# A change to a kernel

A Trainium2 kernel in raw Bass. Each change is traced through the code before it is run; then its result is given, and at the end why.

## The inputs

From the reference program:

~~~python
D_MODEL = 1024
BATCH = 1
SEQ = 512
DEPTH = 1
DEC_BATCH = 8
DEC_SEQ = 1
PAST_LEN = 512
PAGE_SIZE = 128
SSD_HEADS = 16
SSD_HEAD_DIM = 64
SSD_WIDTH = SSD_HEADS * SSD_HEAD_DIM
SSD_GROUPS = 2
SSD_STATE = 128
SSD_CONV = 4
SSD_CONV_DIM = SSD_WIDTH + 2 * SSD_GROUPS * SSD_STATE
SSD_CHUNK = 128
SC_WIDTH = 512
SC_CONV = 3
SB_HEADS = 8
SB_HEAD_DIM = 64
SB_WIDTH = SB_HEADS * SB_HEAD_DIM
SB_BLOCK = 128
SB_BIAS_INIT = -6.0
N_BRANCHES = 3
D_FF = 2816
EPS = 1e-6
IN_SPLITS = (N_BRANCHES * D_MODEL, SSD_WIDTH, SSD_CONV_DIM, SSD_HEADS,
             SC_WIDTH, SC_WIDTH, SC_WIDTH, SB_WIDTH, SB_WIDTH, SB_WIDTH)
IN_COLS = sum(IN_SPLITS)
kernel_name = "hybrid_ssd_shortconv_stickbreaking_macaron_step"
~~~

The reference program's inputs, by name, type and shape:

~~~text
x_prompt: float32 [1, 512, 1024]
x_sample: float32 [8, 1, 1024]
cache_sb_k: float32 [1, 40, 128, 8, 64]
cache_sb_v: float32 [1, 40, 128, 8, 64]
page_table: int32 [8, 4]
state_ssd: float32 [1, 8, 16, 64, 128]
state_ssd_conv: float32 [1, 8, 3, 1536]
state_sc_conv: float32 [1, 8, 2, 512]
ffn1_norm: float32 [1, 1024]
ffn1_w_gate: float32 [1, 1024, 2816]
ffn1_w_up: float32 [1, 1024, 2816]
ffn1_w_down: float32 [1, 2816, 1024]
mix_norm: float32 [1, 1024]
w_in: float32 [1, 1024, 8720]
gate_bias: float32 [1, 3072]
ssd_conv_w: float32 [1, 4, 1536]
ssd_conv_b: float32 [1, 1536]
ssd_dt_bias: float32 [1, 16]
ssd_a_log: float32 [1, 16]
ssd_d: float32 [1, 16]
ssd_norm: float32 [1, 1024]
sc_conv_w: float32 [1, 3, 512]
sb_q_norm: float32 [1, 64]
sb_k_norm: float32 [1, 64]
sb_logit_bias: float32 [1, 8]
w_proj_a: float32 [1, 1024, 1024]
w_proj_b: float32 [1, 512, 1024]
w_proj_c: float32 [1, 512, 1024]
w_out: float32 [1, 1024, 1024]
ffn2_norm: float32 [1, 1024]
ffn2_w_gate: float32 [1, 1024, 2816]
ffn2_w_up: float32 [1, 1024, 2816]
ffn2_w_down: float32 [1, 2816, 1024]
~~~

## The kernel

This version passes the check below. Parts that the changes do not touch are left out, as marked.

~~~python
from contextlib import ExitStack
import concourse.bass as bass
from concourse import mybir
F32 = mybir.dt.float32
F32R = mybir.dt.float32r
I32 = mybir.dt.int32
ALU = mybir.AluOpType
ACT = mybir.ActivationFunctionType
AX_X = mybir.AxisListType.X
ds = bass.ds
P = 128
D = 1024
NP = 512
NS = 8
T = NP + NS
HALF = T // 2
DT = D // P
# ... lines 18 to 20 left out
HD = 64
# ... lines 22 to 25 left out
SSD_T = SSD_HEADS * HD // P
GROUPS = 2
GT = SSD_T // GROUPS
CH = NP // P
# ... lines 30 to 45 left out
GATES = 3 * DT
G_PRE, G_K, G_V, G_POST = 4, NS, NS, 2
# ... lines 48 to 54 left out
U_DT, O_DT = U_FFN1B + 3 * DT, O_FFN1B + DT
U_ATT, O_ATT = U_DT + 1, O_DT + 1
# ... lines 57 to 65 left out
SCORE_AT = [0, 512, 1024, 896]
SCORE_W = [512, 384, 256, 128]
SCORES = 1280
SCORE_PARTS = (slice(896, SCORES), slice(0, 896))
# ... lines 70 to 73 left out
        self.sem, self.n = sem, n
    def now(self, i, k=0):
        return self.n * i + (self.n + k + 1)
    def before(self, i, k=0):
# ... lines 78 to 80 left out
        self.eng, self.sem, self.n, self.step = eng, sem, 0, 0
# ... lines 82 to 90 left out
def build(nc, ins, outs):
    ctx = ExitStack()
    with ctx:
        def sb(name, shape, dt=F32):
            return ctx.enter_context(nc.sbuf_tensor(name, shape, dt))
        def sem(name):
            return ctx.enter_context(nc.semaphore(name))
        ARENA = 128 * 1024
# ... lines 99 to 113 left out
        after = sb("after", [P, P])
# ... lines 115 to 128 left out
        ps = ctx.enter_context(nc.psum_tensor("ps", [P, 8, 512], F32))
# ... lines 130 to 144 left out
        part, _ = plan(ARENA - 4 * T * 40, ("part", [P, DT, T], F32))
# ... lines 146 to 151 left out
        zs, yb, yc, xb, qdec, dt_t, la_t, end_branch = plan(
# ... lines 153 to 155 left out
        qr, kr, vr, qh, kh, v_tok, zb, lg, spl, strict, spl_hi, spl_lo, _ = plan(
# ... lines 157 to 182 left out
        xd, xde, hin, ysq, gbuf, state_0, csb_1, csb_2, at_ = plan(
# ... lines 184 to 187 left out
        b_tok, cbb, scx, sctail, dt_end, at_ = plan(
# ... lines 189 to 225 left out
        acc_read = sem("acc_read")
# ... lines 227 to 245 left out
        def signal(name, n):
            signals.append(Signal(sem(name), n))
            return signals[-1]
# ... lines 249 to 259 left out
        sp_made = signal("sp_made", 4)
        sp_hi_ready = signal("sp_hi_ready", 4)
        sp_ready = signal("sp_ready", 4)
# ... lines 263 to 282 left out
        wd4_ready = signal("wd4_ready", 1)
# ... lines 284 to 286 left out
        pvd_done = signal("pvd_done", SLOTS)
# ... lines 288 to 312 left out
        conv_ready = signal("conv_ready", SLOTS)
        xs_ready = signal("xs_ready", SLOTS)
        xs_turned = signal("xs_turned", 2)
        xd_ready = signal("xd_ready", 2)
        states_ready = signal("states_ready", 2)
        hin_ready = signal("hin_ready", 2)
# ... lines 319 to 321 left out
        seg_ready = signal("seg_ready", 4)
        decay_ready = signal("decay_ready", 4)
        ecs_ready = signal("ecs_ready", 4)
        csc_ready = signal("csc_ready", 4)
        g_ready = signal("g_ready", 4)
        y_summed = signal("y_summed", 2)
        y_ready = signal("y_ready", 2)
# ... lines 329 to 334 stand in the diff
        late_written = [sem("late_written0"), sem("late_written1")]
        ysq_ready = sem("ysq_ready")
        ysum_ready = sem("ysum_ready")
# ... lines 338 to 356 left out
        def round_unit(u0, step, kt):
# ... lines 358 to 361 left out
            nc.scalar.activation(high(u0)[:, 0:kt, :], stage[:, s, 0:kt, :], ACT.Copy).then_inc(hi_ready, 1)
        def rest_unit(u0, step, kt):
            s = u0 % STAGES
            nc.vector.wait_ge(hi_ready, u0 + 1 + step)
            nc.vector.tensor_tensor(low(u0)[:, 0:kt, :], stage[:, s, 0:kt, :], high(u0)[:, 0:kt, :].bitcast(F32),
                                    ALU.subtract).then_inc(unit_split, 1)
        def multiply_unit(u0, step, o0, ostep, kt, rhs, start=True, stop=True, ready=None, span=None):
# ... lines 369 to 371 left out
            if begin == 0:
                if o0 == O_FFN1A + 3:
                    nc.tensor.wait_ge(rms_ready, 1)
                elif start and o0 != O_FFN1A + 2:
                    nc.tensor.wait_ge(acc_read, o0 + 1 + ostep)
                nc.tensor.wait_ge(unit_split, STAGES + u0 + 1 + step)
            for k in range(begin, end):
# ... lines 379 to 381 left out
                for n, (wt, v) in enumerate(((hi_w, hi), (hi_w, lo), (lo_w, hi))):
# ... lines 383 to 390 left out
        def take_gate(u0, o0, g, step=0):
            nc.vector.wait_ge(gate_kept[g % 2], 16 * (g // 2 + 1) + 8 * step)
            wait_unit(nc.vector, u0, step)
            nc.vector.tensor_tensor(halves(evac_buffer(g)[:, :]), acc(o0), halves(rstd[:, :]), ALU.mult
                                    ).then_inc(acc_read, 1)
# ... lines 396 to 399 left out
        def gates_stored(eng, count):
            for b in range(2):
                eng.wait_ge(gate_kept[b], 16 + 8 * count)
        def xg(k):
            return xg_hi[:, k, :], xg_lo[:, k, :]
        def wait_unit(dve, u0, step=0):
            dve.wait_ge(unit_done, SPLITS + u0 + 1 + step)
        def wait_output(eng, o0, step=0):
            eng.wait_ge(acc_read, 2 + o0 + 1 + step)
        def state_ap(dram, t):
            return dram[0, :, 2 * t:2 * t + 2].rearrange("b e p n -> (e p) b n")
        def turned_bank(t):
            return (4, 6)[t % 2]
# ... lines 413 to 422 left out
        def _(sp):
# ... lines 424 to 447 left out
            with sp.Fori(0, SB_T) as t:
                for j in range(8):
                    load_unit(U_ATT + j, 8 * t, w["w_in"][:, :, ds(t * w_in_step[j] + w_in_att[j], P)], DT)
                    if j == 5:
                        sp.wait_ge(qk_normed.sem, qk_normed.now(t, 1))
                        sp.dma_start(outs["k_t"][:, ds(t, 1), :], kh[:, :].unsqueeze(1)).then_inc(kv_written, 16)
                        sp.dma_start(outs["v_t"][:, ds(t, 1), :], vr[:, :].unsqueeze(1)).then_inc(kv_written, 16)
# ... lines 455 to 515 left out
            sp.dma_start(outs["ssd_conv_p"], xb[:, :, NP:NP + 3]).then_inc(out_written, 16)
            sp.dma_start(outs["ssd_conv_s"][:, :, 2, :], xb[:, :, 3 + NP:3 + T]).then_inc(out_written, 16)
# ... lines 518 to 520 left out
            for t in range(SSD_T):
# ... lines 522 to 524 left out
                sp.dma_start(outs["ssd_p"][:, P * t:P * t + P], hin[:, CH, :]).then_inc(hfin_written[0], 16)
# ... lines 526 to 552 left out
        def _(act):
# ... lines 554 to 565 left out
            def inverse_rms(n):
# ... lines 567 to 571 left out
                nc.scalar.activation(rstd[:, :], rstd[:, :], ACT.Exp, scale=-0.5).then_inc(rstd_ready, 1)
            def ffn_a(n, u_a, o_a):
                def turn(a, i):
                    for j in range(4):
# ... lines 576 to 588 left out
                        else:
                            nc.scalar.activation(hid_hi[:, ds(h, 1), :], prod[:, :].unsqueeze(1), ACT.Copy
# ... lines 591 to 611 left out
            round_unit(U_ATT, 0, DT)
            act.wait_ge(consts_set, CONSTS)
            nc.scalar.activation(ones_r[:, :], ones[:, :], ACT.Copy).then_inc(sums_rounded, 1)
            nc.scalar.activation(after_r[:, :], after[:, :], ACT.Copy).then_inc(sums_rounded, 1)
            inverse_rms(1)
            act.wait_ge(landed, 8 * 16)
            with act.Fori(0, SB_T) as t:
                link.loop(t, 2 + 2 * 2 * 2)
                up = 8 * t
                def rms_inverse(k, dst):
                    act.wait_ge(qk_summed.sem, qk_summed.now(t, k))
                    link(nc.scalar.activation(halves(dst), ps[:, 4 + 2 * k:6 + 2 * k, 0:HALF], ACT.Ln,
                                              bias=eps[:, 0:1], scale=1.0 / HD))
                    nc.scalar.activation(dst, dst, ACT.Exp, scale=-0.5).then_inc(qk_root.sem, 1)
                def softplus_log(e):
                    for n, part in enumerate(SCORE_PARTS):
                        act.wait_ge(z_biased.sem, z_biased.now(t, (2 + e, e)[n]))
                        link(nc.scalar.activation(lg[:, e, part], zb[:, e, part], ACT.Abs))
# ... lines 630 to 640 stand in the diff
                round_unit(U_ATT + 1, up, DT)
                round_unit(U_ATT + 2, up, DT)
                wait_output(act, O_ATT, up)
                act.wait_ge(qk_normed.sem, qk_normed.before(t, 1))
                nc.scalar.activation(sq[:, :], qr[:, :], ACT.Square).then_inc(qk_squared.sem, 1)
                round_unit(U_ATT + 3, up, DT)
                wait_output(act, O_ATT + 1, up)
                nc.scalar.activation(prod[:, :], kr[:, :], ACT.Square).then_inc(qk_squared.sem, 1)
                rms_inverse(0, sq[:, :])
                rms_inverse(1, prod[:, :])
# ... lines 651 to 662 stand in the diff
            def pass_gate(g, step=0, first=(U_GATE, O_GATE)):
                round_unit(first[0] + g + 1, step, DT)
                keep_gate(first[1] + g, g, step)
            def round_gate(g):
# ... lines 667 to 670 left out
            nc.scalar.activation(row_e, row_e, ACT.Exp, scale=-1.0).then_inc(prep_a, 1)
# ... lines 672 to 676 left out
            nc.scalar.activation(row_s, row_l, ACT.Exp, scale=-1.0).then_inc(inverse_ready, 1)
# ... lines 678 to 684 left out
            def silu_bc(g, part):
                for k in range(GROUPS):
                    act.wait_ge(bc_conved, GROUPS * g + k + 1)
                    nc.scalar.activation(part[:, k, :], part[:, k, :], ACT.Silu).then_inc(bc_silued, 1)
# ... lines 689 to 700 left out
            link(nc.scalar.activation(lgd[:, :, :, :], lgd[:, :, :, :], ACT.Exp, scale=-1.0))
# ... lines 702 to 704 left out
            nc.scalar.activation(to_end[:, :, :], to_end[:, :, :], ACT.Exp).then_inc(prep_a, 1)
# ... lines 706 to 713 left out
            def decays(t, e):
                h, slot = 2 * t + e, 2 * (t % 2) + e
                act.wait_ge(y_summed.sem, y_summed.now(0, t - 2))
                act.wait_ge(cs_landed[t % 3], 32 * (t // 3 + 1))
                row = csb[t % 3][:, e, :]
                for c in range(CH):
                    last = nc.scalar.activation(gbuf[:, slot, P * c:P * c + P], row[:, P * c:P * c + P],
                                                ACT.Relu, bias=cs_tok[:, c, h:h + 1], scale=-1.0)
                last.then_inc(seg_ready.sem, 1)
                act.wait_ge(seg_ready.sem, seg_ready.now(0, h))
# ... lines 724 to 729 stand in the diff
                nc.scalar.activation(prod[:, NP:T], scprev[:, it, 0, :], ACT.Copy, scale=sc_w[:, 0, it:it + 1]
                                     ).then_inc(first_tap, 1)
            for i in range(NS // SLOTS):
                def silu_x(b):
                    act.wait_ge(conv_ready.sem, conv_ready.now(i, b))
                    nc.scalar.activation(xb[:, ds(SLOTS * i + b, 1), 0:NP], (sq, sumsq)[b % 2][:, 0:NP].unsqueeze(1),
                                         ACT.Silu).then_inc(xs_ready.sem, 1)
                for b in range(SLOTS):
                    g, t = G0_V + b, ds(SLOTS * i + b, 1)
# ... lines 739 to 744 left out
                    nc.scalar.activation(zs[:, t, :], zs[:, t, :], ACT.Silu).then_inc(zs_ready, 1)
                silu_x(SLOTS - 1)
                keep_gate(O_GATE + G0_V + SLOTS - 1, G0_V + SLOTS - 1, SLOTS * i)
            def square_y(t):
                act.wait_ge(y_ready.sem, y_ready.now(0, t))
                if t >= 2:
                    act.wait_ge(ysum_ready, t - 1)
                nc.scalar.activation(ysq[:, t % 2, :], zs[:, t, 0:NP], ACT.Square).then_inc(ysq_ready, 1)
            act.wait_ge(pvd_done.sem, pvd_done.now(NS // SLOTS - 1, SLOTS - 1))
# ... lines 754 to 764 stand in the diff
                    conv_tap(it)
                if t < SSD_T - 1:
                    decays(t + 1, 1)
                if t:
# ... lines 769 to 774 stand in the diff
            round_unit(U_POST + 1, 0, DT)
            act.preload_act_table(ACT.Sigmoid)
            split_y(8, yb[:, :, :], 0, 4)
            square_y(SSD_T - 1)
            round_unit(U_MERGE, 0, DT)
            keep_gate(O_POST, GATES - 2)
            split_y(12, yc[:, :, :], 1, 4)
            keep_gate(O_POST + 1, GATES - 1)
            assert G_POST == 2
# ... lines 784 to 790 left out
            for c in range(DT):
# ... lines 792 to 794 left out
                if c == 0:
                    act.preload_act_table_set("natural_log_exp_and_others")
                    for g in range(GROUPS):
                        act.wait_ge(ysum_spread, g + 1)
                        link(nc.scalar.activation(halves(ysum[:, g, :]), ps[:, 4 + 2 * g:6 + 2 * g, 0:HALF], ACT.Ln,
                                                  bias=eps[:, 0:1], scale=1.0 / (GT * P)))
                        nc.scalar.activation(ysum[:, g, :], ysum[:, g, :], ACT.Exp, scale=-0.5).then_inc(yroot_ready, 1)
                if c in (3, 6):
                    g = c // 3 - 1
                    split_y(GT * g, zs[:, GT * g:GT * g + GT, :], 2 + g, GT)
            for c in range(DT):
# ... lines 806 to 808 left out
                nc.scalar.activation(m_hi[:, c, :], (prod, silu)[c % 2][:, :], ACT.Copy).then_inc(m_hi_ready, 1)
# ... lines 810 to 815 left out
        def _(dve):
            link = Chain(dve, dve_step)
            dve.sem_inc(unit_split, STAGES)
            dve.sem_inc(acc_read, 2)
# ... lines 820 to 822 left out
            nc.vector.memset(blocks[0:HD, 0:HD], 1.0)
            nc.vector.memset(blocks[HD:P, HD:P], 1.0).then_inc(consts_set, 1)
# ... lines 825 to 833 left out
            def scaled(dst, o):
                return nc.vector.tensor_tensor(dst, acc(o), halves(rstd[:, :]), ALU.mult)
            def ffn_a(n, u_a, o_a):
                def turn(a, i):
                    for j in range(4):
# ... lines 839 to 847 left out
                        if j % 2 == 0:
                            wait_unit(dve, u, 4 * i)
                            scaled(halves(silu[:, :]), o).then_inc(acc_read, 1)
                        else:
# ... lines 852 to 854 left out
                            nc.vector.tensor_tensor(halves(prod[:, :]), acc(o), halves(silu[:, :]), ALU.mult
                                                    ).then_inc(acc_read, 1)
# ... lines 857 to 865 left out
            def add_to_x(c, o, factor, n):
                nc.vector.scalar_tensor_tensor(halves(x[:, c, :]), acc(o), factor, halves(x[:, c, :]),
                                               ALU.mult, ALU.add).then_inc(acc_read, 1)
# ... lines 869 to 895 left out
            rest_unit(U_ATT, 0, DT)
# ... lines 897 to 899 left out
            link(nc.vector.tensor_scalar(qk_g[:, 0:1], qk_g[:, 0:1], HD ** -0.5, None, ALU.mult))
            wait_unit(dve, U_DT)
            dve.wait_ge(x_saved, 16 * DT)
            nc.vector.tensor_tensor(halves(dt_t[:, :]), acc(O_DT)[0:SSD_HEADS], halves(rstd[0:SSD_HEADS, :]), ALU.mult
                                    ).then_inc(acc_read, 1)
            nc.vector.memset(xb[:, :, 0:3], 0.0)
            link(nc.vector.tensor_tensor(strict[:, :], upto[:, :], ident[:, :], ALU.subtract))
            with dve.Fori(0, SB_T) as t:
                link.loop(t, 2 * 3 + 1)
                up = 8 * t
                def take(j, dst):
                    rest_unit(U_ATT + j + 1, up, DT)
                    wait_unit(dve, U_ATT + j, up)
                    scaled(dst, O_ATT + j).then_inc(acc_read, 1)
                def take_z(j):
                    take(3 + j, zs[:, ds(2 * t + j, 1), :].rearrange("p o (a b) -> p (o a) b", a=2))
                def take_x(j):
                    take(5 + j, xb[:, ds(3 * t + j, 1), 3:3 + T].rearrange("p o (a b) -> p (o a) b", a=2))
                def bias_z(part):
                    dve.wait_ge(scored.sem, scored.now(t, part))
                    for e in range(2):
                        bias = sb_bias[:, ds(2 * t + e, 1)]
                        if part == 0:
# ... lines 923 to 928 left out
                def mask_diagonal(buf, part):
                    if part == 0:
# ... lines 931 to 933 left out
                    return nc.vector.tensor_tensor(tiles, tiles, strict[:, :].unsqueeze(1).broadcast_to([P, 2, P]),
                                                   ALU.mult)
                def softplus(e):
                    for n, part in enumerate(SCORE_PARTS):
                        dve.wait_ge(log_ready.sem, log_ready.now(t, 2 * e + n))
# ... lines 939 to 948 stand in the diff
                    dve.wait_ge(tail_summed.sem, tail_summed.now(t, e))
                    nc.vector.tensor_tensor(zb[:, e, :], zb[:, e, :], flat[:, 2048:2048 + SCORES], ALU.subtract
                                            ).then_inc(tail_taken.sem, 1)
                def mask_weights(e):
                    dve.wait_ge(w_exped.sem, w_exped.now(t, e))
                    mask_diagonal(zb[:, e, :], 0)
                    mask_diagonal(zb[:, e, :], 1).then_inc(w_ready.sem, 1)
# ... lines 956 to 959 left out
                for k, (raw, hat, inv) in enumerate(((qr, qh, sq), (kr, kh, prod))):
                    dve.wait_ge(qk_root.sem, qk_root.now(t, k))
                    nc.vector.scalar_tensor_tensor(hat[:, :], raw[:, :], qk_g[:, k:k + 1], inv[:, :], ALU.mult,
# ... lines 963 to 996 stand in the diff
            dve.wait_ge(q_turned, 1)
            nc.vector.tensor_copy(q_row[:, :], ps[0:SB_T * NS, 4, 0:P]).then_inc(q_row_ready, 1)
            dve.wait_ge(qk_normed.sem, qk_normed.now(SB_T - 1, 1))
            def pass_gate(g, step=0, first=(U_GATE, O_GATE)):
                rest_unit(first[0] + g + 1, step, DT)
                take_gate(first[0] + g, first[1] + g, g, step)
            def conv(dst, t):
                link(nc.vector.tensor_scalar(dst, xb[:, t, 0:NP], conv_w[:, 0, t:t + 1], conv_w[:, 4, t:t + 1],
                                             ALU.mult, ALU.add))
                for k in range(1, 4):
                    last = nc.vector.scalar_tensor_tensor(dst, xb[:, t, k:k + NP], conv_w[:, k, t:t + 1], dst,
                                                          ALU.mult, ALU.add)
                    if k < 3:
                        link(last)
                return last
            R = SSD_HEADS
            nc.vector.tensor_scalar(dt_t[:, :], dt_t[:, :], ssd_rows[:, 0:1], None, ALU.add).then_inc(prep_d, 1)
            rest_unit(U_GATE + 1, 0, DT)
# ... lines 1015 to 1017 left out
            nc.vector.scalar_tensor_tensor(la_t[:, :], row_s, -1.0, row_e, ALU.add, ALU.subtract).then_inc(s_used, 1)
            take_gate(U_GATE, O_GATE, 0)
            rest_unit(U_GATE + 2, 0, DT)
# ... lines 1021 to 1023 left out
            link(nc.vector.tensor_tensor(row_l, row_l, la_t[:, :], ALU.subtract))
# ... lines 1025 to 1029 left out
            rest_unit(U_GATE + 3, 0, DT)
            take_gate(U_GATE + 2, O_GATE + 2, 2)
            rest_unit(U_GATE + 4, 0, DT)
            take_gate(U_GATE + 3, O_GATE + 3, 3)
            with dve.Fori(0, NS // SLOTS) as i:
                for b in range(SLOTS):
                    pass_gate(G_PRE + b, SLOTS * i)
                    dve.wait_ge(kq_ready.sem, kq_ready.now(i, b))
                    nc.vector.tensor_reduce(zd[:, :, ds(SLOTS * i + b, 1), :].rearrange("p g o h -> p (g o) h"),
                                            pages[:, b, :, :].rearrange("p g (h d) -> p g h d", d=HD), AX_X, ALU.add
                                            ).then_inc(pages_used.sem, 1)
            dve.wait_ge(pages_used.sem, pages_used.now(NS // SLOTS - 1, SLOTS - 1))
            nc.vector.tensor_tensor(zd[:, :, :, :].rearrange("p g b h -> p (g b) h"),
                                    zd[:, :, :, :].rearrange("p g b h -> p (g b) h"),
                                    sb_bias[:, :].unsqueeze(1).broadcast_to([P, PAGES * NS, SB_HEADS]), ALU.add
# ... lines 1045 to 1057 left out
            nc.vector.tensor_tensor(to_end[:, :, :], ps[:, 7, 0:CH * R].rearrange(tok, c=CH), cs_tok[:, :, :],
                                    ALU.subtract).then_inc(prep_d, 1)
# ... lines 1060 to 1062 left out
            nc.vector.tensor_tensor(zd[:, :, :, :], zd[:, :, :, :],
                                    ps[:, 6, 0:PAGES * NS * SB_HEADS].rearrange("p (g b h) -> p g b h", g=PAGES, b=NS),
                                    ALU.subtract).then_inc(wd_raw, 1)
# ... lines 1066 to 1077 left out
            for i in range(NS // SLOTS):
                dve.wait_ge(wd_ready, 1)
                nc.vector.tensor_copy(wd4[:, :, :].rearrange("p g (b h) -> p g b h", b=SLOTS),
                                      zd[:, :, ds(SLOTS * i, SLOTS), :]).then_inc(wd4_ready.sem, 1)
                for b in range(SLOTS):
                    g = G0_V + b
                    rest_unit(U_GATE + g + 1, SLOTS * i, DT)
                    if i and b == 3:
                        for k in range(GROUPS):
                            dve.wait_ge(cb_made, k + 1)
                            chunks = "p (c l) -> p c l"
                            nc.vector.tensor_tensor(cb[:, k, :].rearrange(chunks, c=CH),
                                                    ps[:, (6, 4)[k], :].rearrange(chunks, c=CH),
                                                    upto[:, :].unsqueeze(1).broadcast_to([P, CH, P]), ALU.mult
                                                    ).then_inc(cb_ready, 1)
                    t = ds(SLOTS * i + b, 1)
                    conved = (sq, sumsq)[b % 2][:, 0:NP].unsqueeze(1)
# ... lines 1095 to 1098 left out
                    link(nc.vector.tensor_scalar(conved, xb[:, t, 0:NP], conv_w[:, 0, t], conv_w[:, 4, t], ALU.mult,
                                                 ALU.add))
                    for k in range(1, 4):
                        tap_ = nc.vector.scalar_tensor_tensor(conved, xb[:, t, k:k + NP], conv_w[:, k, t], conved,
# ... lines 1103 to 1109 left out
                    if i and b == 0:
                        dve.wait_ge(bc_summed, 1)
                        dve.wait_ge(xdd_ready, 1)
                        for k in range(GROUPS):
                            tiles = slice(GT * k, GT * k + GT)
                            nc.vector.tensor_tensor(ybase[:, tiles, :], xdd[:, tiles, :],
                                                    ps[:, 6, 256 + NS * k:256 + NS * k + NS].unsqueeze(1).broadcast_to(
# ... lines 1117 to 1123 left out
                dve.wait_ge(pvd_done.sem, pvd_done.now(i, SLOTS - 1))
                nc.vector.tensor_tensor(own_v[:, ds(i, 1), :], ps[:, 7:8, :],
                                        own[:, :, :].rearrange("p h d -> p (h d)").unsqueeze(1), ALU.mult
                                        ).then_inc(own_v_ready, 1)
# ... lines 1128 to 1158 stand in the diff
                            hin[:, c + 1, cols], hin[:, c, cols], ch_dec[:, c, 2 * t + e:2 * t + e + 1],
                            ps[:, 5, P * c + HD * e:P * c + HD * e + HD], ALU.mult, ALU.add)
                last.then_inc(hin_ready.sem, 1)
            def head(t, e):
# ... lines 1163 to 1170 left out
            def tile_y(t):
                x_t = x_tile(t)
                dve.wait_ge(y_summed.sem, y_summed.now(0, t))
                link(nc.vector.scalar_tensor_tensor(x_t, x_t, ssd_cols[:, 0, t:t + 1], ps[:, 7, :], ALU.mult, ALU.add))
                nc.vector.tensor_tensor(zs[:, t, 0:NP], zs[:, t, 0:NP], x_t, ALU.mult).then_inc(y_ready.sem, 1)
# ... lines 1176 to 1180 left out
            def sample_y():
# ... lines 1182 to 1184 left out
                link(nc.vector.tensor_tensor(skip, skip, ssd_cols[:, 0, :].unsqueeze(2).broadcast_to([P, SSD_T, NS]),
# ... lines 1186 to 1189 left out
                sampled = zs[:, :, NP:T]
# ... lines 1191 to 1195 left out
            def sc_unit(it, j):
                u, o = U_SSD + 3 * it + j, O_SSD + 3 * it + j
                wait_unit(dve, u)
                if j == 0:
                    nc.vector.tensor_tensor(halves(silu[:, :]), acc(o), halves(rstd_2), ALU.mult).then_inc(acc_read, 1)
                    wait_output(dve, o)
                elif j == 1:
                    nc.vector.tensor_tensor(halves(scx[:, 2:2 + T]), acc(o), halves(silu[:, :]), ALU.mult
                                            ).then_inc(acc_read, 1)
                    wait_output(dve, o)
                    nc.vector.tensor_copy(sctail[:, it, :], scx[:, NP:2 + T]).then_inc(sc_tail_copied, 1)
                else:
                    nc.vector.tensor_tensor(halves(yb[:, it, :]), acc(o), halves(prod[:, :]), ALU.mult
                                            ).then_inc(acc_read, 1)
# ... lines 1210 to 1218 left out
            for t in range(SSD_T):
# ... lines 1220 to 1223 left out
                if t % 2 == 0:
                    if t:
                        sc_unit(it - 1, 2)
                    rest_unit(u + 1, 0, DT)
                if t == 0:
                    dve.wait_ge(v_summed, 1)
                    nc.vector.tensor_copy(yc[:, :, NP:T].rearrange("p t (i b) -> p t i b", i=NS // SLOTS),
                                          ps[:, 5, 0:SB_T * NS].rearrange("p (i t b) -> p t i b", i=NS // SLOTS, t=SB_T)
# ... lines 1232 to 1246 stand in the diff
                if t % 2 == 0:
                    rest_unit(u + 2, 0, DT)
            tile_y(SSD_T - 1)
            sc_unit(SC_T - 1, 2)
            def low_y(first, src, n, tiles):
                dve.wait_ge(yhi_ready, n + 1)
                nc.vector.tensor_tensor(y_lo[:, first:first + tiles, :], src,
                                        y_hi[:, first:first + tiles, :].bitcast(F32), ALU.subtract).then_inc(y_split, 1)
            dve.wait_ge(hfin_written[0], 16 * SSD_T)
            nc.vector.drain().then_inc(yprod_ready, 1)
            rest_unit(U_POST + 1, 0, DT)
            low_y(8, yb[:, :, :], 0, 4)
            sample_y()
            take_gate(U_POST, O_POST, GATES - 2)
            branches_stored(dve)
            nc.vector.drain().then_inc(yprod_ready, 1)
            rest_unit(U_MERGE, 0, DT)
            low_y(12, yc[:, :, :], 1, 4)
            take_gate(U_POST + 1, O_POST + 1, GATES - 1)
            for c in range(DT):
                rest_unit(U_MERGE + c + 1, 0, DT)
                if c == 0:
                    gates_stored(dve, GATES)
                if c in (5, 6):
                    dve.wait_ge(yprod_ready, c - 2)
                for n, (done, dst) in enumerate(((b_done, part[:, c, :]), (unit_done, silu[:, :]))):
                    dve.wait_ge(gate_open, 2 * c + n + 1)
                    dve.wait_ge(done, c + 1 if n == 0 else SPLITS + U_MERGE + c + 1)
                    nc.vector.tensor_tensor(halves(dst), acc(O_MERGE + n), halves(gates[:, (2 * c + n) % GATE_SLOTS, :]),
                                            ALU.mult).then_inc(acc_read, 1)
                wait_output(dve, O_MERGE + 2 * c + 1)
                link(nc.vector.tensor_tensor(part[:, c, :], part[:, c, :], silu[:, :], ALU.add))
                if c in (1, 2, 4, 5):
# ... lines 1280 to 1282 left out
                    for t in range(first, first + GT // 2):
                        last = nc.vector.scalar_tensor_tensor(zs[:, t, :], zs[:, t, :], ssd_cols[:, 1, t:t + 1],
                                                              ysum[:, g, :], ALU.mult, ALU.mult)
                    if c % 3 == 2:
                        last.then_inc(yprod_ready, 1)
                if c in (3, 6):
                    g = c // 3 - 1
                    low_y(GT * g, zs[:, GT * g:GT * g + GT, :], 2 + g, GT)
            for c in range(DT):
                total = (prod, silu)[c % 2]
                rest_unit(U_MERGE_A + c + 1, 0, DT)
# ... lines 1294 to 1297 left out
                nc.vector.tensor_tensor(halves(total[:, :]), acc(O_MERGE_A + c),
                                        halves(gates[:, (2 * DT + c) % GATE_SLOTS, :]), ALU.mult).then_inc(acc_read, 1)
# ... lines 1300 to 1313 left out
        def _(pool):
# ... lines 1315 to 1352 left out
            with pool.Fori(0, NS // SLOTS) as i:
                for b in range(SLOTS):
# ... lines 1355 to 1358 left out
                    for half in (tiles[:, 0:PAGES // 2], tiles[:, PAGES // 2:PAGES]):
                        last = nc.gpsimd.tensor_tensor(half, half, query.unsqueeze(1).broadcast_to(pair), ALU.mult)
                    last.then_inc(kq_ready.sem, 1)
# ... lines 1362 to 1366 left out
            nc.gpsimd.affine_select(out=e2, in_=e2, compare_op=ALU.is_ge, fill=0.0, base=HD - 1,
                                    pattern=[[-1, SSD_T * P]], channel_multiplier=HD).then_inc(expand_set, 1)
            link(nc.gpsimd.memset(own[:, :, :], 0.0))
            link(nc.gpsimd.memset(token_rows[:, :], 0.0))
            for b in range(SLOTS):
# ... lines 1372 to 1374 left out
                last = nc.gpsimd.memset(token_rows[rows, b:b + 1], 1.0)
            last.then_inc(own_set, 1)
# ... lines 1377 to 1401 left out
            for t in range(SSD_T):
                if t < SSD_T - 3:
                    pool.wait_ge(y_summed.sem, y_summed.now(0, t))
# ... lines 1405 to 1449 left out
        def _(pe):
# ... lines 1451 to 1494 left out
            with pe.Fori(0, SB_T) as t:
# ... lines 1496 to 1518 left out
                def tails(e):
                    if e:
                        pe.wait_ge(tail_taken.sem, tail_taken.now(t, 0))
                    for j in reversed(range(CH)):
                        if j in (3, 1):
                            pe.wait_ge(sp_ready.sem, sp_ready.now(t, 2 * e + (j == 1)))
                        at = SCORE_AT[j]
# ... lines 1526 to 1557 left out
                wait_output(pe, O_ATT + 2, 8 * t)
# ... lines 1559 to 1649 left out
                                     ).then_inc(bc_summed, 1)
            def turn(t):
                pe.wait_ge(xs_ready.sem, xs_ready.now(t // SLOTS, t % SLOTS))
                if t < 2:
# ... lines 1654 to 1659 stand in the diff
                mm.then_inc(xs_turned.sem, 1)
            def dense(begin, end):
                for n in range(begin // DT, (end + DT - 1) // DT):
                    multiply_unit(U_SSD + n, 0, O_SSD + n, 0, DT, xg,
                                  span=(max(begin - DT * n, 0), min(end - DT * n, DT)))
            for t in range(SSD_T):
                dense(12 * t, 12 * t + 4)
                if t == 0:
                    turn(0)
                    pe.wait_ge(b_tok_ready, GROUPS)
                    pe.wait_ge(own_v_ready, NS // SLOTS)
                    for i in range(NS // SLOTS):
                        for k in range(SB_T):
                            mm = nc.tensor.matmul(ps[:, 5, SLOTS * (SB_T * i + k):SLOTS * (SB_T * i + k + 1)],
# ... lines 1674 to 1680 stand in the diff
                for c in range(CH):
                    mm = nc.tensor.matmul(ps[:, 5, P * c:P * c + P], b_tok[:, t // GT, c, :], xde[:, c, :], start=True,
                                          stop=True)
                mm.then_inc(states_ready.sem, 1)
                if t < SSD_T - 1:
                    turn(t + 1)
                dense(12 * t + (4 if t else 8), 12 * t + 12)
# ... lines 1688 to 1693 stand in the diff
                    cols = slice(P * c, P * c + P)
                    for e in range(2):
                        rows = slice(HD * e, HD * e + HD)
                        nc.tensor.matmul(ps[rows, 7, cols], xd[:, t % 2, c, rows], gbuf[:, 2 * (t % 2) + e, cols],
                                         start=True, stop=False)
                    for e in range(2):
                        rows = slice(HD * e, HD * e + HD)
                        mm = nc.tensor.matmul(ps[rows, 7, cols], hin[:, c, rows], csb[t % 3][:, e, cols],
                                              start=False, stop=True)
                mm.then_inc(y_summed.sem, 1)
            for g in range(GATES - G_POST, GATES):
                gate(g, first=(U_POST - (GATES - G_POST), O_POST - (GATES - G_POST)))
# ... lines 1706 to 1712 left out
            with pe.Fori(0, DT // 2) as i:
                for c in range(2):
# ... lines 1715 to 1717 left out
                    for n in range(2):
                        pe.wait_ge(y_split, n + 1)
                        pe.wait_ge(acc_read, o + n + 1 + 4 * i)
                        for k in range(4):
                            for m, (wt, v) in enumerate(((w_hi, y_hi), (w_hi, y_lo), (w_lo, y_hi))):
# ... lines 1723 to 1785 left out
~~~

## The check

Each version is built for the chip and then run in the instruction-level simulator with its race detector on. The run must end, and the outputs must be finite and agree with the reference within bounds. A version can fail by a data race, a semaphore race, a deadlock, NaN or inf, wrong values, a read of memory that it has not written, or a refusal by the build. The simulator fills memory that was never written with NaN and refuses most reads of bytes that still belong to an earlier tile.

## Change 1, to the kernel above

~~~diff
--- before.py
+++ after.py
@@ -329,6 +329,9 @@
         state_landed = [sem("state_landed0"), sem("state_landed1")]
         state_used = signal("state_used", 2)
         first_tap = sem("first_tap")
+        dt_end_made = sem("dt_end_made")
+        xde_ready = signal("xde_ready", 2)
+        first_state = sem("first_state")
         sample_summed = sem("sample_summed")
         late_landed = [sem("late_landed0"), sem("late_landed1")]
         late_b_landed = sem("late_b_landed")
@@ -630,11 +633,10 @@
                         link(nc.scalar.activation(lg[:, e, part], lg[:, e, part], ACT.Exp, scale=-1.0))
                         nc.scalar.activation(lg[:, e, part], lg[:, e, part], ACT.Ln, bias=one[:, 0:1]
                                              ).then_inc(log_ready.sem, 1)
-                def softplus_high(e):
-                    for n, part in enumerate(SCORE_PARTS):
-                        act.wait_ge(sp_made.sem, sp_made.now(t, 2 * e + n))
-                        nc.scalar.activation(spl_hi[:, e, part], spl[:, e, part], ACT.Copy
-                                             ).then_inc(sp_hi_ready.sem, 1)
+                def softplus_high(e, n):
+                    part = SCORE_PARTS[n]
+                    act.wait_ge(sp_made.sem, sp_made.now(t, 2 * e + n))
+                    nc.scalar.activation(spl_hi[:, e, part], spl[:, e, part], ACT.Copy).then_inc(sp_hi_ready.sem, 1)
                 def weights(e):
                     act.wait_ge(tail_taken.sem, tail_taken.now(t, e))
                     nc.scalar.activation(zb[:, e, :], zb[:, e, :], ACT.Exp).then_inc(w_exped.sem, 1)
@@ -651,12 +653,14 @@
                 round_unit(U_ATT + 4, up, DT)
                 round_unit(U_ATT + 5, up, DT)
                 softplus_log(0)
-                softplus_high(0)
+                softplus_high(0, 0)
                 round_unit(U_ATT + 6, up, DT)
+                softplus_high(0, 1)
                 softplus_log(1)
-                softplus_high(1)
+                weights(0)
+                softplus_high(1, 0)
+                softplus_high(1, 1)
                 round_unit(U_ATT + 7, up, DT)
-                weights(0)
                 round_unit(U_ATT + 8, up, DT)
                 weights(1)
             link.end(SB_T)
@@ -724,6 +728,20 @@
                 nc.scalar.activation(row, row, ACT.Exp).then_inc(ecs_ready.sem, 1)
                 nc.scalar.activation(gbuf[:, slot, :], gbuf[:, slot, :], ACT.Exp, scale=-1.0
                                      ).then_inc(decay_ready.sem, 1)
+            def weigh_states(t):
+                act.wait_ge(xd_ready.sem, xd_ready.now(0, t))
+                act.wait_ge(dt_end_made, 1)
+                act.wait_ge(states_ready.sem, states_ready.now(0, t - 1))
+                for c in range(CH):
+                    for e in range(2):
+                        at = P * c + HD * e
+                        last = nc.scalar.activation(xde[:, c, HD * e:HD * e + HD], ps[:, turned_bank(t), at:at + HD],
+                                                    ACT.Copy, scale=dt_end[:, c, 2 * t + e:2 * t + e + 1])
+                last.then_inc(xde_ready.sem, 1)
+            def copy_state(t):
+                act.wait_ge(states_ready.sem, states_ready.now(0, t))
+                act.wait_ge(y_summed.sem, y_summed.now(0, t - 1))
+                nc.scalar.activation(hin[:, 1, :], ps[:, 5, 0:P], ACT.Copy).then_inc(first_state, 1)
             def conv_tap(it):
                 wait_output(act, O_SSD + 3 * it + 1)
                 nc.scalar.activation(prod[:, 0:NP], scx[:, 0:NP], ACT.Copy, scale=sc_w[:, 0, it:it + 1])
@@ -754,11 +772,13 @@
             act.wait_ge(prep_d, 7)
             round_unit(U_SSD + 1, 0, DT)
             decays(0, 0)
+            weigh_states(0)
             decays(0, 1)
             for t in range(SSD_T):
                 it, u = t // 2, U_SSD + 3 * (t // 2)
                 if t:
                     round_unit(u + (1, 3)[t % 2], 0, DT)
+                copy_state(t)
                 if t < SSD_T - 1:
                     decays(t + 1, 0)
                 if t % 2:
@@ -769,6 +789,8 @@
                     square_y(t - 1)
                 if t % 2 == 0:
                     round_unit(u + 2, 0, DT)
+                if t < SSD_T - 1:
+                    weigh_states(t + 1)
             def split_y(first, src, n, tiles):
                 act.wait_ge(yprod_ready, n + 1)
                 nc.scalar.activation(y_hi[:, first:first + tiles, :], src, ACT.Copy).then_inc(yhi_ready, 1)
@@ -939,10 +961,12 @@
                         link(nc.vector.scalar_tensor_tensor(spl[:, e, part], zb[:, e, part], 0.0, lg[:, e, part],
                                                             ALU.max, ALU.add))
                         mask_diagonal(spl[:, e, :], n).then_inc(sp_made.sem, 1)
-                    for n, part in enumerate(SCORE_PARTS):
-                        dve.wait_ge(sp_hi_ready.sem, sp_hi_ready.now(t, 2 * e + n))
-                        nc.vector.tensor_tensor(spl_lo[:, e, part], spl[:, e, part], spl_hi[:, e, part].bitcast(F32),
-                                                ALU.subtract).then_inc(sp_ready.sem, 1)
+                def softplus_low(e, n):
+                    part = SCORE_PARTS[n]
+                    dve.wait_ge(sp_hi_ready.sem, sp_hi_ready.now(t, 2 * e + n))
+                    nc.vector.tensor_tensor(spl_lo[:, e, part], spl[:, e, part], spl_hi[:, e, part].bitcast(F32),
+                                            ALU.subtract).then_inc(sp_ready.sem, 1)
+                def log_beta(e):
                     link(nc.vector.scalar_tensor_tensor(zb[:, e, :], zb[:, e, :], 0.0, lg[:, e, :], ALU.min,
                                                         ALU.subtract))
                 def take_tail(e):
@@ -963,34 +987,35 @@
                                                    ALU.mult).then_inc(qk_normed.sem, 1)
                 dve.wait_ge(qk_normed.sem, qk_normed.now(t, 0))
                 link(nc.vector.tensor_copy(qdec[:, ds(t, 1), :], qh[:, NP:T].unsqueeze(1)))
+                def take_rest(j, dst):
+                    wait_unit(dve, U_ATT + j, up)
+                    scaled(dst.rearrange("p o (a b) -> p (o a) b", a=2), O_ATT + j).then_inc(acc_read, 1)
                 take_z(0)
                 bias_z(0)
                 rest_unit(U_ATT + 5, up, DT)
                 bias_z(1)
                 softplus(0)
-                wait_unit(dve, U_ATT + 4, up)
-                scaled(zs[:, ds(2 * t + 1, 1), :].rearrange("p o (a b) -> p (o a) b", a=2), O_ATT + 4
-                       ).then_inc(acc_read, 1)
+                softplus_low(0, 0)
+                rest_unit(U_ATT + 6, up, DT)
+                softplus_low(0, 1)
+                log_beta(0)
+                take_rest(4, zs[:, ds(2 * t + 1, 1), :])
                 dve.wait_ge(v_turned.sem, v_turned.now(t))
                 nc.vector.tensor_copy(v_tok[:, :, :], ps[:, 7, :].rearrange("p (c d) -> p c d", c=CH)
                                       ).then_inc(v_tok_ready.sem, 1)
-                rest_unit(U_ATT + 6, up, DT)
+                take_tail(0)
                 softplus(1)
-                wait_unit(dve, U_ATT + 5, up)
-                scaled(xb[:, ds(3 * t, 1), 3:3 + T].rearrange("p o (a b) -> p (o a) b", a=2), O_ATT + 5
-                       ).then_inc(acc_read, 1)
+                softplus_low(1, 0)
+                softplus_low(1, 1)
+                mask_weights(0)
+                take_rest(5, xb[:, ds(3 * t, 1), 3:3 + T])
                 rest_unit(U_ATT + 7, up, DT)
-                take_tail(0)
-                mask_weights(0)
-                wait_unit(dve, U_ATT + 6, up)
-                scaled(xb[:, ds(3 * t + 1, 1), 3:3 + T].rearrange("p o (a b) -> p (o a) b", a=2), O_ATT + 6
-                       ).then_inc(acc_read, 1)
+                log_beta(1)
+                take_rest(6, xb[:, ds(3 * t + 1, 1), 3:3 + T])
                 take_tail(1)
                 rest_unit(U_ATT + 8, up, DT)
                 mask_weights(1)
-                wait_unit(dve, U_ATT + 7, up)
-                scaled(xb[:, ds(3 * t + 2, 1), 3:3 + T].rearrange("p o (a b) -> p (o a) b", a=2), O_ATT + 7
-                       ).then_inc(acc_read, 1)
+                take_rest(7, xb[:, ds(3 * t + 2, 1), 3:3 + T])
                 dve.wait_ge(pv_done.sem, pv_done.now(t, 1))
                 nc.vector.tensor_copy(yc[:, ds(t, 1), 0:NP], ps[:, 7:8, :]).then_inc(yc_ready.sem, 1)
             link.end(SB_T)
@@ -1128,31 +1153,27 @@
                 dve.wait_ge(own_v_ready, i + 1)
             dve.wait_ge(pvd_done.sem, pvd_done.now(NS // SLOTS - 1, SLOTS - 1))
             dve.wait_ge(prep_a, 6)
-            link(nc.vector.tensor_tensor(dt_end[:, :, :], dt_tok[:, :, :], to_end[:, :, :], ALU.mult))
+            nc.vector.tensor_tensor(dt_end[:, :, :], dt_tok[:, :, :], to_end[:, :, :], ALU.mult).then_inc(dt_end_made, 1)
             dve.wait_ge(xs_ready.sem, xs_ready.now(NS // SLOTS - 1, SLOTS - 1))
             def tile_xd(t):
                 dve.wait_ge(xs_turned.sem, xs_turned.now(0, t))
                 turned = ps[:, turned_bank(t), :].rearrange("p (c h d) -> p c h d", c=CH, h=2)
                 nc.vector.tensor_tensor(xd[:, t % 2, :, :].rearrange("p c (h d) -> p c h d", h=2), turned,
                                         dt_tok[:, :, 2 * t:2 * t + 2].unsqueeze(3).broadcast_to([P, CH, 2, HD]),
-                                        ALU.mult)
-                dve.wait_ge(states_ready.sem, states_ready.now(0, t - 1))
-                nc.vector.tensor_tensor(xde[:, :, :].rearrange("p c (h d) -> p c h d", h=2), turned,
-                                        dt_end[:, :, 2 * t:2 * t + 2].unsqueeze(3).broadcast_to([P, CH, 2, HD]),
                                         ALU.mult).then_inc(xd_ready.sem, 1)
             tile_xd(0)
             nc.vector.memset(hin[:, 0, :], 0.0)
-            gates_stored(dve, GATES - G_POST)
             dve.wait_ge(zs_ready, SSD_T)
             rstd_2 = sumsq[:, :]
             link(nc.vector.tensor_tensor(rstd_2, rstd[:, :], rstd[:, :], ALU.mult))
             def tile_states(t):
                 dve.wait_ge(states_ready.sem, states_ready.now(0, t))
+                dve.wait_ge(first_state, t + 1)
                 if t:
                     dve.wait_ge(hfin_written[0], 16 * t)
-                last = nc.vector.tensor_copy(hin[:, 1, :], ps[:, 5, 0:P])
                 for c in range(1, CH):
-                    link(last)
+                    if c > 1:
+                        link(last)
                     for e in range(2):
                         cols = slice(HD * e, HD * e + HD)
                         last = nc.vector.scalar_tensor_tensor(
@@ -1232,15 +1253,17 @@
                                           ).then_inc(yc_sampled, 1)
                     nc.vector.memset(scx[:, 0:2], 0.0)
                 tile_states(t)
+                if t < SSD_T - 1:
+                    tile_xd(t + 1)
                 if t % 2:
                     sc_unit(it, 1)
                     rest_unit(u + 3, 0, DT)
                 head(t, 0)
                 head(t, 1)
+                if t == 0:
+                    gates_stored(dve, GATES - G_POST)
                 if t % 2 == 0:
                     sc_unit(it, 0)
-                if t < SSD_T - 1:
-                    tile_xd(t + 1)
                 if t % 2:
                     sc_conv(it)
                 state_c(t)
@@ -1654,6 +1677,7 @@
                     pe.wait_ge(cb_ready, (2, 1)[t])
                 else:
                     pe.wait_ge(xd_ready.sem, xd_ready.now(0, t - 2))
+                    pe.wait_ge(xde_ready.sem, xde_ready.now(0, t - 2))
                 for c in range(CH):
                     mm = nc.tensor.transpose(ps[:, turned_bank(t), P * c:P * c + P], x_tile(t)[:, P * c:P * c + P],
                                              ident[:, :])
@@ -1674,7 +1698,7 @@
                                                   own_v[:, i, P * k:P * k + P], token_rows[:, :], start=True, stop=True)
                     mm.then_inc(v_summed, 1)
                     dense(4, 8)
-                pe.wait_ge(xd_ready.sem, xd_ready.now(0, t))
+                pe.wait_ge(xde_ready.sem, xde_ready.now(0, t))
                 pe.wait_ge(hin_ready.sem, hin_ready.now(0, t - 1))
                 if t == 0:
                     pe.wait_ge(yc_sampled, 1)
@@ -1688,6 +1712,7 @@
                 for e in range(2):
                     pe.wait_ge(g_ready.sem, g_ready.now(0, 2 * t + e))
                     pe.wait_ge(csc_ready.sem, csc_ready.now(0, 2 * t + e))
+                pe.wait_ge(xd_ready.sem, xd_ready.now(0, t))
                 pe.wait_ge(hin_ready.sem, hin_ready.now(0, t))
                 pe.wait_ge(y_ready.sem, y_ready.now(0, t - 1))
                 for c in range(CH):
~~~

### Trace

1. The diff, hunk by hunk.
 - New semaphores: `dt_end_made`, `xde_ready` (Signal, n=2), `first_state`.
 - ACT attention: `softplus_high(e, n)` is split by part; `weights(0)` moves ahead of `softplus_high(1, *)` and of the rounding of unit 7.
 - ACT: `weigh_states(t)` reads PSUM bank 4 or 6 and writes `xde`; `copy_state(t)` reads bank 5 and writes `hin[:, 1, :]`.
 - ACT loop: the calls to these two.
 - DVE attention: `softplus` is split into `softplus`, `softplus_low` and `log_beta`; `take_rest` is named; takes and tails are reordered.
 - DVE SSD: `dt_end` signals ACT; `tile_xd` loses its `xde` half and the `states_ready` wait; `tile_states` loses its copy; `gates_stored` moves after `head(0, 1)`; `tile_xd(t + 1)` moves ahead of the heads.
 - PE: `turn` also waits on `xde_ready`; states wait on `xde_ready`; y waits on `xd_ready`.

2. Chain counts in the attention loops. ACT declares `2 + 2 * 2 * 2` = 10: two in `rms_inverse`, then Abs and Exp for 2 parts and 2 heads, 8. The diff adds none. DVE declares `2 * 3 + 1` = 7: `qdec` 1, two per `softplus`, one per `log_beta`, 1 + 2*3 = 7. The counts agree.

3. Do the reordered attention buffers stay ordered? `log_beta(e)` overwrites `zb[:, e, :]`. ACT's Abs read of it ended before `log_ready`, which `softplus(e)` waits for. `lg[:, e, :]` is rewritten only in the next trip, after a later `z_biased`. `softplus_low(e, n)` waits `sp_hi_ready.now(t, 2e+n)`; DVE increments 0,1,2,3 on `sp_ready` in that order, and ACT calls high in the order (0,0),(0,1),(1,0),(1,1). The indices match. `take_tail(0)` still follows the linked `log_beta(0)`, and `take_tail(1)` follows `log_beta(1)`. Tails overwrite score banks only after `sp_ready`, which still follows both `bias_z` calls.

4. Does the attention order close a cycle? ACT `weights(0)` needs `take_tail(0)`, which needs PE `tails(0)`, which needs `sp_ready` 0 and 1. ACT gives high(0,0) and high(0,1) first; between them stands the rounding of unit 6. DVE needs only `rest_unit(U_ATT + 6)`, `take_rest(4)` and `v_turned` before the tail. `softplus(1)` on DVE needs ACT's `softplus_log(1)`, issued before `weights(0)`. `softplus_high(1, *)` then needs `softplus(1)`, and `mask_weights(0)` comes after `softplus_low(1, 1)`. No cycle appears between ACT and DVE.

5. PE in the same loop: `multiply_unit` waits `acc_read >= o0 + 1 + ostep`, and `acc_read` begins at 2, so output o needs output o-2 taken. Unit 6 needs output 4, taken before `take_tail(0)`. Unit 7 needs output 5, now taken after `take_tail(0)`. If PE issued unit 7 before `tails(0)` this would hang. The deciding lines, in the gap 1559 to 1649, are left out; the printed lines do not show such an order. Unit 8 needs output 6, taken before `take_tail(1)`.

6. `weigh_states(t)`. First trip t=0: `xd_ready.now(0,0)` = 3, so `tile_xd(0)` has finished reading bank 4; no two engines read that bank at once. `dt_end_made` 1 covers `dt_end`. `states_ready.now(0,-1)` = 2 is the preloaded value. At t=3: `xd_ready` 6, `states_ready` 5, so states(2) have read `xde`. At t=7: 10 and 9. The arena bytes under `xde` are safe because DVE's earlier waits reach ACT through `xd_ready`. The Trainium skill's ScalarE page gives a per-partition pointer scale and SBUF or PSUM operands, so the Copy is legal. Eight writes cover 4 chunks times 2 halves, all 512 columns, with the increment on the last.

7. Who overwrites the turned bank? `turn(t)` for t>=2 waits `xd_ready` and `xde_ready` at `now(0, t - 2)` = t+1; bank(t) equals bank(t-2). PE's later use of banks 4-7 for `ysum` follows states(7), which waited `xde_ready` 10. Closed.

8. `copy_state(t)`. It writes `hin[:, 1, :]`. PE y(t-1) read that row: `y_summed.now(0, t-1)` is waited. DVE's scan of t-1 ended before `hin_ready`, which y(t-1) waited. SP reads row `CH` = 4, not row 1. `tile_states(t)` waits `first_state >= t + 1` before reading either row 1 or bank 5, so both the data and the bank are ordered. PE states(t+1) wait `hin_ready.now(0, t)`, which follows that read. At t=0, DVE's `yc` copy from bank 5 precedes states(0) by `yc_sampled`. Skipping the link at c=1 is right, since no DVE write feeds c=1.

9. Does `tile_xd(t + 1)` overwrite `xd` still read? Slot (t+1)%2 was read by y(t-1). It waits `xs_turned.now(0, t+1)`, raised by a transpose issued after y(t-1). The Trainium skill's TensorE page says matmuls complete in program order, so the reads are over; `states_ready(t)`, already waited by `tile_states(t)`, gives the same.

10. Does PE y(t) see `xd`? It waits `xd_ready.now(0, t)` directly; states(t) use only `xde`.

11. Cycle in the SSD loop. t=0: ACT `weigh_states(0)` sits between `decays(0,0)` and `decays(0,1)`; it needs PE `turn(0)` after `dense(0, 4)`, whose unit was split earlier. `copy_state(0)` needs states(0): `xde_ready` 3 and `yc_sampled`, given. DVE then reaches `tile_xd(1)`, needing `turn(1)`, which PE issues right after states(0) and before `dense(8, 12)`. t=1: ACT rounds u+3 after unit u+1 finishes; PE finishes it in `dense(12, 16)`, before states(1), which need `weigh_states(1)` from ACT's trip 0. `conv_tap` needs `sc_unit(0, 1)`, after `tile_xd(2)`, whose `turn(2)` needs `xd_ready` 3 and `xde_ready` 3. t=7: no turn, no weigh; `copy_state(7)` needs y(6), whose heads came in trip 6. No cycle.

12. The moved `gates_stored`. What DVE writes between the old and new places: `sumsq`, `w_lo`, `yc`, `scx`, `hin`, `xd`, head outputs. `silu` is first written by `sc_unit(0, 0)`, after the new place, and `prod` by `conv_tap` later still. The gate loop already used `sq` and `sumsq` for conv beside gates, so those are not the stored buffers. `evac_buffer` and `head` are left out, so any aliasing there is not shown.

13. Weighing. No printed fault remains. Unseen PE order (step 5) and `evac_buffer` (step 12) leave some risk. The riskiest new access is ACT's write of `hin[:, 1, :]` from bank 5, closed by `act.wait_ge(y_summed.sem, y_summed.now(0, t - 1))` together with `dve.wait_ge(first_state, t + 1)`. The forecast is a pass.

Verdict before the run: it passes the check (chance of passing: 82 in 100).

### Result

The version passed the check. It also gave the right result on a Trainium2 chip.

## Why change 1 passed

A near version failed with a data race:

~~~text
PsumBankConflict: PSUM bank conflict (core 0): Activation READ(ps) and the earlier DVE READ(ps) both use PSUM bank 4, partitions 0-31, and nothing orders them: the earlier instruction is DVE instruction #525 and engine Activation is only synchronized with DVE instructions through #524.
Prior Instruction I-3753 : DVE TensorTensor wait:S[xs_turned]>=3 out=[dt.float32@xd_108_set:[[1024, 128], [1, 512]]] in=[dt.float32@ps_set+2048:[[4096, 128], [1, 512]], dt.float32@dt_tok_93_set:[[64, 128], [16, 4], [1, 2], [0, 64]]] op=AluOpType.mult  update:S[xd_ready]++1
[cut]
~~~

From that version to this one:

~~~diff
--- before.py
+++ after.py
@@ -730,5 +730,5 @@
                                      ).then_inc(decay_ready.sem, 1)
             def weigh_states(t):
-                act.wait_ge(xs_turned.sem, xs_turned.now(0, t))
+                act.wait_ge(xd_ready.sem, xd_ready.now(0, t))
                 act.wait_ge(dt_end_made, 1)
                 act.wait_ge(states_ready.sem, states_ready.now(0, t - 1))
@@ -772,6 +772,6 @@
             act.wait_ge(prep_d, 7)
             round_unit(U_SSD + 1, 0, DT)
+            decays(0, 0)
             weigh_states(0)
-            decays(0, 0)
             decays(0, 1)
             for t in range(SSD_T):
@@ -785,5 +785,4 @@
                     conv_tap(it)
                 if t < SSD_T - 1:
-                    weigh_states(t + 1)
                     decays(t + 1, 1)
                 if t:
@@ -791,4 +790,6 @@
                 if t % 2 == 0:
                     round_unit(u + 2, 0, DT)
+                if t < SSD_T - 1:
+                    weigh_states(t + 1)
             def split_y(first, src, n, tiles):
                 act.wait_ge(yprod_ready, n + 1)
@@ -1253,4 +1254,6 @@
                     nc.vector.memset(scx[:, 0:2], 0.0)
                 tile_states(t)
+                if t < SSD_T - 1:
+                    tile_xd(t + 1)
                 if t % 2:
                     sc_unit(it, 1)
@@ -1262,6 +1265,4 @@
                 if t % 2 == 0:
                     sc_unit(it, 0)
-                if t < SSD_T - 1:
-                    tile_xd(t + 1)
                 if t % 2:
                     sc_conv(it)
~~~

The change gives PSUM bank 4 (or 6), `turned_bank(t)`, two readers on different engines: `tile_xd(t)` on DVE reads it for `xd`, and `weigh_states(t)` on ACT reads it for `xde`. Both only read. The message still counts two engines' reads of one bank and partitions as a conflict unless ordered, and the Trainium skill's PSUM page says the same of the chip: ScalarE-read with VectorE-read raises `PSUM_COLLISION`.

The line that keeps it right is `act.wait_ge(xd_ready.sem, xd_ready.now(0, t))`. `xd_ready` is incremented by the DVE multiply that reads the bank, so ACT reads only after that read completes. For t=0 the value is 3.

The near version waited on `xs_turned.now(0, t)` instead. That orders ACT after PE's transpose only. The message shows the pair: an Activation read of bank 4 against DVE instruction I-3753, which waits `S[xs_turned]>=3` and updates `S[xd_ready]++1`, that is `tile_xd(0)`. ACT was synchronized with DVE only through #524, one instruction short of #525.

The later wait makes ACT depend on `tile_xd(t + 1)`. This version also issues that call earlier on DVE, right after `tile_states(t)`, and moves `weigh_states(t + 1)` to the end of ACT's trip.

The trace in hindsight. The forecast was right. Step 6 decided it: "`tile_xd(0)` has finished reading bank 4; no two engines read that bank at once", with `xd_ready` 3, which recounts correctly from `now(0, 0)` = 2·0 + (2 + 0 + 1). Its other values recount too: 6 and 5 at t=3, 10 and 9 at t=7. Step 13 named the write of `hin[:, 1, :]` as the riskiest access, whereas the near version broke at the bank read closed in step 6. Steps 5 and 12 rested on left-out lines (PE's order of unit 7 and `tails(0)`; `evac_buffer` and `head`), and step 7's remark on `ysum` also leaned on unprinted PE lines. The pass settles these doubts for the simulator, and the run on the chip gave the right result.

To carry over. When work on a PSUM bank is split so that two engines read it, check that the second reader is ordered after the first reader's instruction, for example by a wait on a semaphore raised by that instruction, and not merely after the bank's producer; two unordered reads conflict as well.
